# A change to a kernel

A Trainium2 kernel in raw Bass. Each change is traced through the code before it is run; then its result is given, and at the end why.

## The inputs

From the reference program:

~~~python
D_MODEL = 1024
BATCH = 1
SEQ = 512
DEPTH = 1
CHUNK = 64
HEAD_DIM = 64
SB_HEADS = 8
FOX_HEADS = 8
SB_WIDTH = SB_HEADS * HEAD_DIM
FOX_WIDTH = FOX_HEADS * HEAD_DIM
MIX_WIDTH = SB_WIDTH + FOX_WIDTH
FFN_HIDDEN = 2816
Q_BLOCK = 128
N_SUBLAYERS = 3
EPS = 1e-6
IN_COLS = 3 * SB_WIDTH + 4 * FOX_WIDTH + FOX_HEADS
kernel_name = 'hybrid_stickbreak_forgetting_macaron_block'
_drawn_inputs = setup_inputs
def setup_inputs(seed: int = 0) -> dict:
    key = jax.random.key(seed)
    ks = jax.random.split(key, 24)
    f32 = jnp.float32
    def nrm(k, shape, s):
        return jax.random.normal(k, shape, f32) * s
    def gain(k, shape):
        return 1.0 + 0.05 * jax.random.normal(k, shape, f32)
    d = D_MODEL
    return {
        'x': jax.random.normal(ks[0], (BATCH, SEQ, d), f32),
        'c': jax.random.normal(ks[1], (BATCH, d), f32),
        'w_ada': nrm(ks[2], (DEPTH, d, 3 * N_SUBLAYERS * d), 0.5 * d ** -0.5),
        'b_ada': nrm(ks[3], (DEPTH, 3 * N_SUBLAYERS * d), 0.02),
        'g_ffn1': gain(ks[4], (DEPTH, d)),
        'w_ffn1_up': nrm(ks[5], (DEPTH, d, 2 * FFN_HIDDEN), d ** -0.5),
        'w_ffn1_down': nrm(ks[6], (DEPTH, FFN_HIDDEN, d), FFN_HIDDEN ** -0.5),
        'g_mix': gain(ks[7], (DEPTH, d)),
        'w_in': nrm(ks[8], (DEPTH, d, IN_COLS), d ** -0.5),
        'b_forget': 2.0 + 0.5 * jax.random.normal(ks[9], (DEPTH, FOX_HEADS), f32),
        'g_fox_q': gain(ks[10], (DEPTH, HEAD_DIM)),
        'g_fox_k': gain(ks[11], (DEPTH, HEAD_DIM)),
        'g_sb_out': gain(ks[12], (DEPTH, SB_WIDTH)),
        'g_fox_out': gain(ks[13], (DEPTH, FOX_WIDTH)),
        'w_out': nrm(ks[14], (DEPTH, MIX_WIDTH, d), MIX_WIDTH ** -0.5),
        'g_ffn2': gain(ks[15], (DEPTH, d)),
        'w_ffn2_up': nrm(ks[16], (DEPTH, d, 2 * FFN_HIDDEN), d ** -0.5),
        'w_ffn2_down': nrm(ks[17], (DEPTH, FFN_HIDDEN, d), FFN_HIDDEN ** -0.5),
        'g_final': gain(ks[18], (d,)),
    }
def setup_inputs(seed=0):
    import zlib
    import numpy as np
    out = dict(_drawn_inputs(seed))
    spreads = {}
    factors = {'g_ffn1': 7.599,
     'g_mix': 3.992,
     'g_fox_q': 8.0,
     'g_fox_k': 8.0,
     'g_sb_out': 27.889,
     'g_fox_out': 42.478,
     'g_ffn2': 7.903}
    for name, (base, spread) in spreads.items():
        noise = np.random.default_rng([zlib.crc32(name.encode()), seed]).standard_normal(out[name].shape)
        drawn = base * np.exp(spread * noise) if base else spread * noise
        out[name] = __import__('jax').numpy.asarray(drawn.astype(out[name].dtype))
    for name, factor in factors.items():
        out[name] = (out[name] * factor).astype(out[name].dtype)
    return out
~~~

## The kernel

This version passes the check below. Parts that the changes do not touch are left out, as marked.

~~~python
from contextlib import ExitStack
import concourse.bass as bass
from concourse import mybir
ALU = mybir.AluOpType
ACT = mybir.ActivationFunctionType
F32 = mybir.dt.float32
F32R = mybir.dt.float32r
BF16 = mybir.dt.bfloat16
AX_X = mybir.AxisListType.X
EXP_LN_SET = "natural_log_exp_and_others"
P = 128
SEQ = 512
TB = SEQ // P
D = 1024
KC = D // P
FFN = 2816
FC = FFN // P
HD = 64
JOBS = 8
SBJ = 4
EPS = 1e-6
N_CONSTS = 17
NEG = -(2.0 ** 126)
WS = 1024
DOWN_PARTS = ((0, 8), (8, 8), (16, 6))
NAT_PARTS = ((0, 2), (2, 2), (4, 1), (5, 1)) + tuple((k, 2) for k in range(6, 22, 2))
NADA = 9 * KC
# ... lines 28 to 30 left out
T_MIX = T_DOWN1 + 3 * KC
N_MIX = 4 * 2 + 2 * JOBS + (JOBS - SBJ)
T_OUT = T_MIX + N_MIX
T_UP2 = T_OUT + KC
T_DOWN2 = T_UP2 + 2 * FC
N_TILES = T_DOWN2 + 2 * len(NAT_PARTS)
RAW = 4
SPLIT = 2
UNITS = (
# ... lines 40 to 45 left out
PT_BLOCKS = 13
ZERO_BLOCK = 11
def chunks():
    order = [("v", 0), ("q", 0), ("k", 0)]
    for j in range(JOBS):
        if j + 1 < JOBS:
            order += [("q", j + 1), ("k", j + 1)]
            if j + 1 >= SBJ:
                order.append(("g", j + 1))
        if j % 2 == 0 and j // 2 + 1 < 4:
            order.append(("v", j // 2 + 1))
    out, tile = [], T_MIX
    for kind, n in order:
        out.append((kind, n, {"v": 0, "q": 0, "k": 1, "g": 0}[kind], tile))
        tile += 2 if kind == "v" else 1
    assert tile == T_MIX + N_MIX
    return out
CHUNKS = chunks()
def mixer_steps():
    steps, norms, pending = [], [], []
    def flush():
        while pending:
            steps.append(("norm", pending.pop(0)))
    def square(kind, n, chunk=None):
        flush()
        norms.append((kind, n, chunk))
        steps.append(("square", len(norms) - 1))
        pending.append(len(norms) - 1)
    def proj(c, part, half):
        kind, n, _, tile = CHUNKS[c]
        steps.append(("proj", tile + part, c, half))
        flush()
        if half == 1:
            steps.append(("split", tile + part + SPLIT))
            if kind != "v" or part == 1:
                if kind in "qk" and n >= SBJ:
                    square(kind, n, c)
                else:
                    steps.append(("evac", c))
    def halves(c):
        return [(c, part, half) for part in range(2 if CHUNKS[c][0] == "v" else 1) for half in range(2)]
    for c in range(3):
        for item in halves(c):
            proj(*item)
    ahead = 3
    for j in range(JOBS):
        items = []
        while ahead < len(CHUNKS) and (CHUNKS[ahead][1] == (j // 2 + 1 if CHUNKS[ahead][0] == "v" else j + 1)
                                       and not (CHUNKS[ahead][0] == "v" and j % 2)):
            items += halves(ahead)
            ahead += 1
        per = -(-len(items) // 5)
        gaps = [items[g * per:(g + 1) * per] for g in range(5)]
        def gap(g):
            for item in gaps[g]:
                proj(*item)
            flush()
        steps += [("scores", j, 0), ("scores", j, 1)]
        if j:
            steps.append(("values", j - 1, 1))
            square("o", j - 1)
        steps.append(("weigh", j, 0))
        gap(0)
        steps += [("weigh", j, 1), ("exp", j, 0), ("turn", j, 0), ("scores", j, 2)]
        gap(1)
        steps += [("weigh", j, 2), ("exp", j, 1), ("turn", j, 1), ("scores", j, 3)]
        gap(2)
        steps += [("weigh", j, 3), ("exp", j, 2), ("turn", j, 2), ("scores", j, 4)]
        gap(3)
        steps += [("values", j, 0), ("weigh", j, 4), ("exp", j, 3), ("turn", j, 3)]
        gap(4)
        more = j + 1 < JOBS and j + 1 >= SBJ
        if more:
            steps.append(("decay", j + 1, 0))
        steps += [("exp", j, 4), ("turn", j, 4)]
        if more:
            steps.append(("decay", j + 1, 1))
    steps.append(("values", JOBS - 1, 1))
    square("o", JOBS - 1)
    flush()
    assert ahead == len(CHUNKS)
    return steps, norms
STEPS, NORMS = mixer_steps()
def hybrid_block_kernel(
    nc: bass.Bass, x, c, w_ada, b_ada, g_ffn1, w_ffn1_up, w_ffn1_down, g_mix, w_in, b_forget,
    g_fox_q, g_fox_k, g_sb_out, g_fox_out, w_out, g_ffn2, w_ffn2_up, w_ffn2_down, g_final, out,
):
    ctx = ExitStack()
    with ctx:
        def sem(name):
            return ctx.enter_context(nc.semaphore(name))
        slab = ctx.enter_context(nc.sbuf_tensor("slab", [P, 207 * 256], F32))
        top = [0]
        def size(shape, dt):
            n = 2 if dt == BF16 else 4
            for s in shape[1:]:
                n *= s
            return -(-n // 32) * 32
        def at(name, shape, dt, offset):
            return nc.alloc_sbuf_tensor_at(name, shape, dt, offset=slab_base + offset)
        def keep(name, shape, dt=F32):
            t = at(name, shape, dt, top[0])
            top[0] += size(shape, dt)
            return t
# ... lines 150 to 170 left out
        small = keep("small", [P, 32])
        tmp_a = keep("tmp_a", [P, 2, SEQ])
        tmp_b = keep("tmp_b", [P, 2, SEQ])
# ... lines 174 to 201 left out
        sig = keep("sig", [P, 2, SEQ])
# ... lines 203 to 208 left out
        bank = [ctx.enter_context(nc.psum_tensor(f"bank{i}", [P, SEQ], F32)) for i in range(8)]
# ... lines 210 to 228 left out
            sem("wf_split"), sem("wf_split_hi"), sem("f_logit"), sem("f_act"), sem("f_dve"))
        chunk_hi, qk_ready, v_ready = (
            sem("chunk_hi"), sem("qk_ready"), sem("v_ready"))
        g_copy, g_exp, g_plus, g_ready = sem("g_copy"), sem("g_exp"), sem("g_plus"), sem("g_ready")
        s_done, relu_done, abs_done, eneg_done, e_ready, scan_done, d_ready, p_ready_sb = (
            sem("s_done"), sem("relu_done"), sem("abs_done"), sem("eneg_done"), sem("e_ready"),
            sem("scan_done"), sem("d_ready"), sem("p_ready_sb"))
        even_scored = sem("even_scored")
        max_done, zf_ready, exp_done, inv_done, p_ready_fx = (
            sem("max_done"), sem("zf_ready"), sem("exp_done"), sem("inv_done"), sem("p_ready_fx"))
# ... lines 239 to 254 left out
        def col(row, n=1):
            return vcol[:, row:row + n]
        R_BADA, R_G = 0, (NADA, NADA + KC, NADA + 2 * KC)
        R_GO = NADA + 3 * KC
        R_C = R_GO + JOBS
        R_GQ, R_GK = R_C + KC, R_C + KC + 1
        def tile8(buf, slot, k=KC):
            return buf[:, slot, 0:WS].rearrange("p (k n) -> p k n", k=KC)[:, 0:k, :]
        def tile4(buf, slot):
            return buf[:, slot, :].rearrange("p (k n) -> p k n", k=4)
        def tile2(buf, slot):
            return buf[:, slot, :].rearrange("p (k n) -> p k n", k=2)
        def turned(u):
            if u in (0, 4):
                return [(u // 4, slice(3, 13, 3), slice(0, 4))]
            if u in (1, 3):
                return [(u // 3, slice(2, 9, 3), slice(0, 3)), (u // 3, slice(0, 1), slice(3, 4))]
            return [(0, slice(1, 5, 3), slice(0, 2)), (1, slice(1, 5, 3), slice(2, 4))]
        def blocks(b, which):
            return b[:].rearrange("p (b n) -> p b n", n=P)[:, which, :]
        def norm_of(what, j):
            return [n for n, e in enumerate(NORMS) if e[0:2] == (what, j)][0]
        def chunk_read(ci):
            what, n, _, _ = CHUNKS[ci]
            if what == "v":
                return v_ready, 2 * n + 2
            if what == "g":
                return g_copy, n - SBJ + 1
            if n < SBJ:
                return qk_ready, 2 * n + 1 + int(what == "k")
            return nrm_f32, norm_of(what, n) + 1
        def z_read(unit):
            return (d_ready, unit + 1) if unit < 5 * SBJ else (max_done, unit - 5 * SBJ + 1)
        def tile_used(t):
            half, n = divmod(t - T_DOWN2, len(NAT_PARTS))
            if half >= 0 and n == len(NAT_PARTS) - 1:
                return out_acc, TB * (half + 1)
            return w_used, t + 1 - max(half, 0)
        def stat_uses(until):
            n = 0
            for step in STEPS:
                n += step[0] in ("norm", "decay")
                if step == until:
                    return n
        block = ctx.enter_context(nc.Block())
        @block.gpsimd
        def _(pool):
            g = nc.gpsimd
            made = [0]
            def link(ins):
                made[0] += 1
                ins.then_inc(consts, 1)
                pool.wait_ge(consts, made[0])
            def select(buf, compare, fill, base, width):
                link(g.affine_select(out=buf[:], in_=buf[:], compare_op=compare, fill=fill, base=base,
                                     pattern=[[-1, width]], channel_multiplier=1))
# ... lines 311 to 333 left out
            def load_w(t, slot, dst, src, first=False):
                if not first:
                    sp.wait_ge(w_lo_done, t - RAW + 1)
                sp.dma_start(dst, src).then_inc(w_in_sem[slot], 16)
            def load_up(ffn, base, f, j, first=False):
                for half in range(2):
                    load_w(base + 2 * f + half, 2 * j + half, tile8(w_raw, 2 * j + half),
                           up_v[ffn][:, :, bass.ds(f * P + half * FFN, P)], first)
            def load_ada(a, slot, first=False):
                if not first:
                    sp.wait_ge(ada_red, a - 1)
                sp.dma_start(ada_w[:, slot, :, :], ada_v[:, :, bass.ds(a * P, P)]).then_inc(ada_in[slot], 16)
# ... lines 346 to 414 left out
        def _(pe):
            mm = nc.tensor.matmul
            def three(dst, wh, wl, xh, xl, start, stop, skip=False):
                mm(dst, wh, xh, start=start, stop=False, skip_group_check=skip)
                mm(dst, wh, xl, start=False, stop=False, skip_group_check=skip)
                return mm(dst, wl, xh, start=False, stop=stop, skip_group_check=skip)
            def split_ready(t):
                pe.wait_ge(w_lo_done, t + 1)
# ... lines 423 to 434 left out
            def sum_squares(s):
                pe.wait_ge(sq_added, KC * (s + 1))
                if s == 0:
                    pe.wait_ge(vec_cols, 1)
                mm(bank[6][:], ones[:, 0:1].broadcast_to([P, P]), ssum[:], start=True, stop=True).then_inc(sum_done, 1)
            def ada_column(a, slot, first=False):
                pe.wait_ge(ada_red, a + 1)
                if not first:
                    pe.wait_ge(ada_out, a - 1)
                mm(bank[4 + slot][:, 0:1], ada_acc[:, slot, :], ones[:], start=True, stop=True).then_inc(ada_col, 1)
# ... lines 445 to 474 left out
            def ffn_up(base, hid0, h0, with_ada):
                for j in range(2):
                    up_pair(base, j, j, hid0, h0, with_ada, True)
                with pe.Fori(1, FC // 2) as i:
                    for j in range(2):
                        up_pair(base, 2 * i + j, j, hid0, h0, with_ada, False)
# ... lines 481 to 508 left out
            for step in STEPS:
# ... lines 510 to 586 left out
                        last = three(bank[6][:, q0 * P:], vh, vl, ph, pl_, h == 0 and kb == 0,
                                     h == 1 and kb == TB - 1)
                    last.then_inc(pv_done, 1)
                elif kind == "norm":
                    m = step[1]
                    pe.wait_ge(nsq_done, m + 1)
                    if stats:
# ... lines 594 to 596 left out
                elif kind == "decay":
# ... lines 598 to 605 left out
                    stats += 1
            pe.wait_ge(nrm_lo, len(NORMS))
            with pe.Fori(0, KC // 4) as i:
                for j in range(4):
# ... lines 610 to 648 left out
        def _(act):
            a = nc.scalar.activation
            def split_hi(t, slot=None, raw=None, gate_used=True):
                s = t % SPLIT if slot is None else slot
                r = t % RAW if raw is None else raw
                act.wait_ge(w_in_sem[r], turns(t, r))
                if gate_used:
                    act.wait_ge(*(tile_used(t - SPLIT) if isinstance(t, int) else (w_used, t - SPLIT + 1)))
                a(w_hi[:, s, :], w_raw[:, r, :], ACT.Copy).then_inc(w_hi_done, 1)
            def turns(t, r):
                return 4 * t + 16 - 4 * r
# ... lines 660 to 671 left out
            def make_rstd(s):
                act.wait_ge(sum_done, s + 1)
                a(rstd[:], bank[6][:], ACT.Ln, bias=EPS, scale=1.0 / D).then_inc(ln_done, 1)
                act.wait_ge(ln_done, s + 1)
                a(rstd[:], rstd[:], ACT.Exp, scale=-0.5).then_inc(rstd_done, 1)
            def make_h(s):
                act.wait_ge(coef, s + 1)
                for k in range(KC):
                    n = KC * s + k
                    act.wait_ge(xn_done, n + 1)
                    if k >= 2:
                        act.wait_ge(h_done, n - 1)
                    a(tmp_b[:, k % 2, :], tmp_a[:, k % 2, :], ACT.Identity, scale=amp[:, k:k + 1],
                      bias=ada[:, 3 * KC * s + k:3 * KC * s + k + 1]).then_inc(h_full, 1)
                    act.wait_ge(h_full, n + 1)
                    a(h_hi[:, k, :], tmp_b[:, k % 2, :], ACT.Copy).then_inc(h_hi_done, 1)
            def ada_copy(n, slot):
                act.wait_ge(ada_col, n + 1)
                a(ada_raw[:, bass.ds(n, 1)], bank[4 + slot][:, 0:1], ACT.Copy).then_inc(ada_out, 1)
# ... lines 691 to 697 left out
            def up_chunk(base, f, j, hid0, with_ada):
                for half in range(2):
                    t = base + 2 * f + half
                    split_hi(t + SPLIT, half, (2 * j + half + SPLIT) % RAW)
                    if half == 0:
                        a(tmp_a[:, j, :], bank[j][:], ACT.Silu).then_inc(silu_done, 1)
                    if with_ada:
                        ada_copy(ADA0 + 2 * f + half, half)
                act.wait_ge(hid_f32, hid0 + f + 1)
                a(hid_hi[:, bass.ds(f, 1), :], tmp_b[:, j:j + 1, :], ACT.Copy).then_inc(hid_hi_done, 1)
            def ffn_up(base, hid0, with_ada):
                nc.scalar.preload_act_table_set("silu_and_others")
                for j in range(2):
                    up_chunk(base, j, j, hid0, with_ada)
                with act.Fori(1, FC // 2) as i:
                    for j in range(2):
                        up_chunk(base, 2 * i + j, j, hid0, with_ada)
# ... lines 715 to 745 left out
            for step in STEPS:
# ... lines 747 to 749 left out
                elif kind == "evac":
                    ci = step[1]
                    what, n, b, tile = CHUNKS[ci]
                    act.wait_ge(w_used, tile + (2 if what == "v" else 1))
                    if what == "v":
                        if n >= 2:
# ... lines 756 to 761 left out
                    elif what == "g":
                        act.wait_ge(g_copy, gates + 1)
                        a(sig[:, n % 2, :], sig[:, n % 2, :], ACT.Exp, scale=-1.0).then_inc(g_exp, 1)
                        gates += 1
                    else:
                        if n >= 2:
                            act.wait_ge(s_done, 5 * (n - 1))
                        a(qk_hi[:, n % 2, int(what == "k"), :], bank[b][:], ACT.Copy,
                          scale=0.125 if what == "q" else 1.0).then_inc(chunk_hi, 1)
                        n_hi += 1
                elif kind == "square":
# ... lines 773 to 776 left out
                    else:
                        act.wait_ge(w_used, CHUNKS[ci][3] + 1)
                    if m:
                        act.wait_ge(stat_done, stats)
                    else:
                        act.wait_ge(f_dve, 3)
                    a(ssum[:], bank[6 if what == "o" else CHUNKS[ci][2]][:], ACT.Square).then_inc(nsq_done, 1)
                elif kind == "norm":
                    m = step[1]
                    what, n, ci = NORMS[m]
                    stats += 1
                    act.wait_ge(stat_done, stats)
                    if m:
                        act.wait_ge(nrm_f32, m)
                    a(rstd[:], bank[7][:], ACT.Ln, bias=EPS).then_inc(stat_read, 1)
                    act.wait_ge(stat_read, stats)
                    a(rstd[:], rstd[:], ACT.Exp, scale=-0.5).then_inc(nrstd_done, 1)
                    if what == "o":
                        if n >= SBJ:
                            act.wait_ge(nrm_gated, n - SBJ + 1)
                        else:
                            act.wait_ge(nrm_f32, m + 1)
                        a(o_hi[:, n, :], nrm[:], ACT.Copy, scale=col(R_GO + n)).then_inc(nrm_hi, 1)
                    else:
                        act.wait_ge(nrm_f32, m + 1)
                        act.wait_ge(s_done, 5 * (n - 1))
                        a(qk_hi[:, n % 2, int(what == "k"), :], nrm[:], ACT.Copy,
                          scale=gq8[:] if what == "q" else col(R_GK)).then_inc(nrm_hi, 1)
                elif kind == "decay":
                    _, j, h = step
                    stats += 1
                    act.wait_ge(stat_done, stats)
                    if j > SBJ:
                        act.wait_ge(*z_read(5 * j - 1))
                    a(f_keys[:, h, :], bank[7][:], ACT.Copy).then_inc(stat_read, 1)
                elif kind == "weigh" and step[1] < SBJ:
                    unit = 5 * step[1] + step[2]
                    buf = tmp_a[:, unit % 2, :]
                    act.wait_ge(relu_done, unit + 1)
                    if unit >= 2:
                        act.wait_ge(scan_done, unit - 1)
                    a(buf, bank[2 + unit % 2][:], ACT.Abs).then_inc(abs_done, 1)
                    act.wait_ge(abs_done, unit + 1)
                    a(buf, buf, ACT.Exp, scale=-1.0).then_inc(eneg_done, 1)
                    act.wait_ge(eneg_done, unit + 1)
                    a(buf, buf, ACT.Ln, bias=1.0).then_inc(e_ready, 1)
                elif kind == "exp":
                    _, j, u = step
                    unit = 5 * j + u
                    buf = tmp_b[:, unit % 2, :]
                    if j < SBJ:
                        act.wait_ge(d_ready, unit + 1)
                        a(buf, buf, ACT.Exp).then_inc(p_ready_sb, 1)
                    else:
                        fx = unit - 5 * SBJ
                        act.wait_ge(zf_ready, fx + 1)
                        for s, (h, i, c0) in enumerate(UNITS[u]):
                            seg = buf[:, c0:c0 + (i + 1) * P]
                            last = a(seg, seg, ACT.Exp, bias=small[:, 4 * (unit % 2) + s:4 * (unit % 2) + s + 1],
                                     accum_out=small[:, 8 + 4 * (unit % 2) + s:9 + 4 * (unit % 2) + s])
                        last.then_inc(exp_done, 1)
                elif kind == "turn":
                    _, j, u = step
                    unit = 5 * j + u
                    act.wait_ge(t_done, unit + 1)
# ... lines 842 to 846 left out
            with act.Fori(0, KC // 4) as i:
                for j in range(4):
# ... lines 849 to 851 left out
                    act.wait_ge(sq_added, n + 2 * KC - 1)
                    a(tmp_a[:, j % 2:j % 2 + 1, :], xT[:, bass.ds(n, 1), :], ACT.Square).then_inc(sq_done, 1)
            make_rstd(2)
            make_h(2)
# ... lines 856 to 864 left out
            def square_out(i, tb):
                act.wait_ge(x3_done, TB * i + tb + 1)
                if TB * i + tb >= 2:
                    act.wait_ge(ssq_done, TB * i + tb - 1)
                a(tmp_b[:, tb % 2, :], x2_nat[:, tb, i * 512:(i + 1) * 512], ACT.Square,
                  accum_out=small[:, 16 + TB * i + tb:17 + TB * i + tb]).then_inc(ssq_done, 1)
            def down_tiles(i, parts):
                for n in parts:
                    t = T_DOWN2 + n + SPLIT
                    split_hi(len(NAT_PARTS) * i + t, t % SPLIT, t % RAW)
# ... lines 875 to 888 left out
        def _(dve):
            v = nc.vector
            def split_lo(t, slot=None, raw=None):
                s = t % SPLIT if slot is None else slot
                r = t % RAW if raw is None else raw
                dve.wait_ge(w_hi_done, t + 1)
                v.tensor_tensor(w_lo[:, s, :], w_raw[:, r, :], w_hi[:, s, :].bitcast(F32), ALU.subtract)\
                    .then_inc(w_lo_done, 1)
            def add_square(n, j):
                dve.wait_ge(sq_done, n + 1)
                dve.wait_ge(sq_added, n)
                v.tensor_tensor(ssum[:], ssum[:], tmp_a[:, j % 2, :], ALU.add).then_inc(sq_added, 1)
# ... lines 901 to 906 left out
            def ada_tile(n, slot, first=False):
                dve.wait_ge(ada_in[slot], 8 * n + 16 - 8 * slot)
                v.tensor_tensor(ada_w[:, slot, :, :], ada_w[:, slot, :, :],
                                cond[:].rearrange("p (k o) -> p k o", o=1).broadcast_to([P, KC, P]), ALU.mult)\
                    .then_inc(ada_prod, 1)
                dve.wait_ge(ada_prod, n + 1)
                if not first:
                    dve.wait_ge(ada_col, n - 1)
                v.tensor_reduce(ada_acc[:, slot, :], ada_w[:, slot, :, :].rearrange("p k n -> p n k"), AX_X, ALU.add)\
                    .then_inc(ada_red, 1)
# ... lines 917 to 924 left out
            def coefficients(s, lo, hi):
                dve.wait_ge(ada_out, hi)
                v.tensor_tensor(ada[:, lo:hi], ada_raw[:, lo:hi], col(R_BADA + lo, hi - lo), ALU.add)\
                    .then_inc(coef_dve, 1)
                dve.wait_ge(coef_dve, 2 + s)
                if s:
                    dve.wait_ge(h_full, KC * s)
                v.scalar_tensor_tensor(amp[:], ada[:, (3 * s + 1) * KC:(3 * s + 2) * KC], 1.0, col(R_G[s], KC),
                                       ALU.add, ALU.mult).then_inc(coef, 1)
            def normed(s):
                dve.wait_ge(rstd_done, s + 1)
                for k in range(KC):
                    n = KC * s + k
                    if k >= 2:
                        dve.wait_ge(h_full, n - 1)
                    v.tensor_tensor(tmp_a[:, k % 2, :], xT[:, k, :], rstd[:], ALU.mult).then_inc(xn_done, 1)
                    if k:
                        h_low(n - 1)
                h_low(KC * s + KC - 1)
            def h_low(n):
                k = n % KC
                dve.wait_ge(h_hi_done, n + 1)
                v.tensor_tensor(h_lo[:, k, :], tmp_b[:, k % 2, :], h_hi[:, k, :].bitcast(F32), ALU.subtract)\
                    .then_inc(h_done, 1)
# ... lines 949 to 965 left out
            def ffn_up(base, hid0, with_ada):
                for j in range(2):
                    up_chunk(base, j, j, hid0, with_ada, True, j == 0)
                with dve.Fori(1, FC // 2) as i:
                    for j in range(2):
                        up_chunk(base, 2 * i + j, j, hid0, with_ada, False)
# ... lines 972 to 985 left out
            with dve.Fori(0, 2) as i:
                for j in range(4):
# ... lines 988 to 999 left out
                    dve.wait_ge(sq_added, n + KC)
                    v.tensor_tensor(ssum[:], ssum[:], tmp_a[:, j % 2, :], ALU.add).then_inc(sq_added, 1)
            coefficients(1, 3 * KC, 6 * KC)
            normed(1)
            dve.wait_ge(mix_zero, 5)
            dve.wait_ge(f_act, 4)
            f_z, f_e = ssum[0:JOBS, :], nrm[0:JOBS, :]
            v.tensor_scalar(f_z, f_z, 0.0, None, ALU.min).then_inc(f_dve, 1)
            dve.wait_ge(f_dve, 1)
            v.tensor_scalar(gq8[:], col(R_GQ), 0.125, None, ALU.mult).then_inc(f_dve, 1)
            v.tensor_tensor_scan(f_e, f_z, f_e, 0.0, ALU.add, ALU.subtract).then_inc(f_dve, 1)
            dve.wait_ge(f_dve, 3)
            dve.wait_ge(f_act, 5)
            v.tensor_tensor(f_cum[32:32 + JOBS, :], f_e, f_cum[0:JOBS, :].bitcast(F32), ALU.subtract)\
                .then_inc(f_dve, 1)
            n_hi, v_count, gates = 0, 0, 0
            for step in STEPS:
                kind = step[0]
                if kind == "split":
                    split_lo(step[1])
                elif kind == "evac":
                    ci = step[1]
                    what, n, b, tile = CHUNKS[ci]
                    if what == "v":
                        for half in range(2):
                            n_hi += 1
                            dve.wait_ge(chunk_hi, n_hi)
                            dst = (n % 2, slice(4 * half, 4 * half + 4), slice(0, 3, 2))
                            v.tensor_tensor(v_lo[:, dst[0], dst[1], dst[2], :],
# ... lines 1029 to 1031 left out
                    elif what == "g":
                        dve.wait_ge(w_used, tile + 1)
                        if n >= SBJ + 2:
                            dve.wait_ge(nrm_gated, n - SBJ - 1)
                        v.tensor_copy(sig[:, n % 2, :], bank[b][:]).then_inc(g_copy, 1)
                        dve.wait_ge(g_copy, gates + 1)
                        dve.wait_ge(g_exp, gates + 1)
                        v.tensor_scalar(sig[:, n % 2, :], sig[:, n % 2, :], 1.0, None, ALU.add).then_inc(g_plus, 1)
                        dve.wait_ge(g_plus, gates + 1)
                        v.reciprocal(sig[:, n % 2, :], sig[:, n % 2, :]).then_inc(g_ready, 1)
                        gates += 1
                    else:
                        n_hi += 1
                        dve.wait_ge(chunk_hi, n_hi)
                        v.scalar_tensor_tensor(qk_lo[:, n % 2, int(what == "k"), :], bank[b][:],
                                               0.125 if what == "q" else 1.0,
                                               qk_hi[:, n % 2, int(what == "k"), :].bitcast(F32),
                                               ALU.mult, ALU.subtract).then_inc(qk_ready, 1)
                elif kind == "norm":
                    m = step[1]
                    what, n, ci = NORMS[m]
                    dve.wait_ge(nrstd_done, m + 1)
# ... lines 1054 to 1060 left out
                    if what == "o":
                        if n >= SBJ:
                            dve.wait_ge(g_ready, n - SBJ + 1)
                            v.tensor_tensor(nrm[:], nrm[:], sig[:, n % 2, :], ALU.mult).then_inc(nrm_gated, 1)
                            dve.wait_ge(nrm_gated, n - SBJ + 1)
                        dve.wait_ge(nrm_hi, m + 1)
                        v.scalar_tensor_tensor(o_lo[:, n, :], nrm[:], col(R_GO + n), o_hi[:, n, :].bitcast(F32),
                                               ALU.mult, ALU.subtract).then_inc(nrm_lo, 1)
                    else:
                        dve.wait_ge(nrm_hi, m + 1)
                        v.scalar_tensor_tensor(qk_lo[:, n % 2, int(what == "k"), :], nrm[:],
                                               gq8[:] if what == "q" else col(R_GK),
                                               qk_hi[:, n % 2, int(what == "k"), :].bitcast(F32),
                                               ALU.mult, ALU.subtract).then_inc(nrm_lo, 1)
                elif kind == "weigh":
                    _, j, u = step
                    unit = 5 * j + u
                    zb, buf = bank[2 + unit % 2], tmp_b[:, unit % 2, :]
                    dve.wait_ge(s_done, unit + 1)
                    if unit >= 2:
                        dve.wait_ge(t_done, unit - 1)
                    if j < SBJ:
                        v.tensor_scalar(buf, zb[:], 0.0, None, ALU.max).then_inc(relu_done, 1)
                        dve.wait_ge(relu_done, unit + 1)
                        dve.wait_ge(e_ready, unit + 1)
                        for h, i, c0 in UNITS[u]:
                            n = (i + 1) * P
                            back = slice(c0 + n - 1, c0 - 1 if c0 else None, -1)
                            last = v.tensor_tensor_scan(buf[:, back], tmp_a[:, unit % 2, back], buf[:, back],
                                                        0.0, ALU.add, ALU.add)
                        last.then_inc(scan_done, 1)
                        dve.wait_ge(scan_done, unit + 1)
                        v.tensor_tensor(buf, zb[:], buf, ALU.subtract).then_inc(d_ready, 1)
                    else:
                        fx = unit - 5 * SBJ
                        if u == 0:
                            dve.wait_ge(stat_read, stat_uses(("decay", j, 1)))
                        if fx >= 2:
                            dve.wait_ge(exp_done, fx - 1)
                        s0 = 4 * (unit % 2)
                        for s, (h, i, c0) in enumerate(UNITS[u]):
# ... lines 1102 to 1105 left out
                        last.then_inc(max_done, 1)
                        dve.wait_ge(max_done, fx + 1)
                        ns = len(UNITS[u])
                        v.tensor_scalar(small[:, s0:s0 + ns], small[:, s0:s0 + ns], -1.0, None, ALU.mult)\
                            .then_inc(zf_ready, 1)
                elif kind == "exp" and step[1] >= SBJ:
                    _, j, u = step
                    unit = 5 * j + u
                    fx = unit - 5 * SBJ
                    buf, s0, ns = tmp_b[:, unit % 2, :], 8 + 4 * (unit % 2), len(UNITS[u])
                    dve.wait_ge(exp_done, fx + 1)
                    v.reciprocal(small[:, s0:s0 + ns], small[:, s0:s0 + ns]).then_inc(inv_done, 1)
                    dve.wait_ge(inv_done, fx + 1)
                    for s, (h, i, c0) in enumerate(UNITS[u]):
                        seg = buf[:, c0:c0 + (i + 1) * P]
                        last = v.tensor_scalar(seg, seg, small[:, s0 + s:s0 + s + 1], None, ALU.mult)
                    last.then_inc(p_ready_fx, 1)
                elif kind == "turn":
                    _, j, u = step
                    unit = 5 * j + u
                    dve.wait_ge(pt_hi_done, unit + 1)
# ... lines 1127 to 1154 left out
            def finish(i, tb):
                dve.wait_ge(out_acc, TB * i + tb + 1)
                if i:
                    dve.wait_ge(x3_done, TB * i + tb - 1)
                elif tb >= 2:
                    dve.wait_ge(x3_done, tb - 1)
                v.tensor_tensor(tmp_a[:, tb % 2, :], bank[tb][:], gate_row[:, i * 512:(i + 1) * 512], ALU.mult)\
                    .then_inc(scaled, 1)
                dve.wait_ge(scaled, TB * i + tb + 2)
                half = x2_nat[:, tb, i * 512:(i + 1) * 512]
                v.tensor_tensor(half, tmp_a[:, tb % 2, :], half, ALU.add).then_inc(x3_done, 1)
# ... lines 1166 to 1183 left out
_INS = ["x", "c", "w_ada", "b_ada", "g_ffn1", "w_ffn1_up", "w_ffn1_down", "g_mix", "w_in", "b_forget", "g_fox_q",
        "g_fox_k", "g_sb_out", "g_fox_out", "w_out", "g_ffn2", "w_ffn2_up", "w_ffn2_down", "g_final"]
_OUTS = [((1, SEQ, D), "float32")]
def kernel(**inputs):
# ... lines 1188 to 1193 left out
    for name in _INS:
        a = _np.ascontiguousarray(inputs[name])
        arrays[f"in_{name}_dram"] = a
        args.append(nc.dram_tensor(f"in_{name}_dram", a.shape, _mybir.dt.from_np(a.dtype), kind="ExternalInput").ap())
    for i, (shape, dtype) in enumerate(_OUTS):
        dt = _mybir.dt.from_np(_np.dtype(dtype))
        args.append(nc.dram_tensor(f"out_{i}_dram", shape, dt, kind="ExternalOutput").ap())
# ... lines 1201 to 1204 left out
~~~

## The check

Each version is built for the chip and then run in the instruction-level simulator with its race detector on. The run must end, and the outputs must be finite and agree with the reference within bounds. A version can fail by a data race, a semaphore race, a deadlock, NaN or inf, wrong values, a read of memory that it has not written, or a refusal by the build. The simulator fills memory that was never written with NaN and refuses most reads of bytes that still belong to an earlier tile. The race detector takes semaphore waits and drains, with what follows from them, as order. Queue order serves between TensorE's matmuls and transposes, except in the row-tile case below; on another engine it does not order a compute instruction's write after an earlier compute instruction's read, whatever the distance. It also counts as data races, when nothing orders them, two engines on one PSUM bank and 32-partition quadrant, reads included; two matmuls from different row tiles of one tiling mode into one bank and quadrant; and two Pool instructions in which different Q7 cores both read or both write the same 16 partitions, the cores being counted from each operand's start partition. A wait on an engine's compute instruction covers its earlier compute instructions. Most reads of SBUF or PSUM bytes last written under another tensor's name are refused, padding included.

## Change 1, to the kernel above

~~~diff
--- before.py
+++ after.py
@@ -47,84 +47,81 @@
 ZERO_BLOCK = 11
 def chunks():
     order = [("v", 0), ("q", 0), ("k", 0)]
-    for j in range(JOBS):
-        if j + 1 < JOBS:
-            order += [("q", j + 1), ("k", j + 1)]
-            if j + 1 >= SBJ:
-                order.append(("g", j + 1))
-        if j % 2 == 0 and j // 2 + 1 < 4:
-            order.append(("v", j // 2 + 1))
+    order += [("q", 1), ("k", 1), ("v", 1), ("q", 2), ("k", 2), ("q", 3), ("k", 3), ("v", 2), ("q", 4), ("k", 4),
+              ("g", 4), ("q", 5), ("k", 5), ("g", 5), ("q", 6), ("k", 6), ("v", 3), ("q", 7), ("k", 7), ("g", 6),
+              ("g", 7)]
     out, tile = [], T_MIX
     for kind, n in order:
-        out.append((kind, n, {"v": 0, "q": 0, "k": 1, "g": 0}[kind], tile))
+        out.append((kind, n, {"v": 0, "q": 0, "k": 1, "g": n % 2}[kind], tile))
         tile += 2 if kind == "v" else 1
     assert tile == T_MIX + N_MIX
     return out
 CHUNKS = chunks()
 def mixer_steps():
-    steps, norms, pending = [], [], []
-    def flush():
-        while pending:
-            steps.append(("norm", pending.pop(0)))
-    def square(kind, n, chunk=None):
-        flush()
+    steps, norms, chains, evacs = [], [], [], []
+    def tick():
+        if evacs:
+            steps.append(evacs.pop(0))
+        if chains:
+            steps.append(chains[0].pop(0))
+            if not chains[0]:
+                chains.pop(0)
+    def head_norm(kind, n, chunk=None):
+        m = len(norms)
         norms.append((kind, n, chunk))
-        steps.append(("square", len(norms) - 1))
-        pending.append(len(norms) - 1)
-    def proj(c, part, half):
+        chains.append([("square", m), ("stat", m), ("scale", m), ("part", m)])
+    queue = [(c, part, half) for c, chunk in enumerate(CHUNKS)
+             for part in range(2 if chunk[0] == "v" else 1) for half in range(2)]
+    at_start = 8
+    def proj():
+        c, part, half = queue.pop(0)
         kind, n, _, tile = CHUNKS[c]
         steps.append(("proj", tile + part, c, half))
-        flush()
         if half == 1:
             steps.append(("split", tile + part + SPLIT))
             if kind != "v" or part == 1:
                 if kind in "qk" and n >= SBJ:
-                    square(kind, n, c)
+                    head_norm(kind, n, c)
                 else:
-                    steps.append(("evac", c))
-    def halves(c):
-        return [(c, part, half) for part in range(2 if CHUNKS[c][0] == "v" else 1) for half in range(2)]
-    for c in range(3):
-        for item in halves(c):
-            proj(*item)
-    ahead = 3
-    for j in range(JOBS):
-        items = []
-        while ahead < len(CHUNKS) and (CHUNKS[ahead][1] == (j // 2 + 1 if CHUNKS[ahead][0] == "v" else j + 1)
-                                       and not (CHUNKS[ahead][0] == "v" and j % 2)):
-            items += halves(ahead)
-            ahead += 1
-        per = -(-len(items) // 5)
-        gaps = [items[g * per:(g + 1) * per] for g in range(5)]
-        def gap(g):
-            for item in gaps[g]:
-                proj(*item)
-            flush()
-        steps += [("scores", j, 0), ("scores", j, 1)]
-        if j:
+                    evacs.append(("evac", c))
+    total = len(queue)
+    for _ in range(at_start):
+        proj()
+        tick()
+    tick()
+    units = [(j, u) for j in range(JOBS) for u in range(5)]
+    for p, (j, u) in enumerate(units):
+        before = units[p - 1] if p else None
+        due = min(total, at_start + PACE * (p + 1) // 10)
+        steps.append(("scores", j, u))
+        if u == 1 and j:
             steps.append(("values", j - 1, 1))
-            square("o", j - 1)
-        steps.append(("weigh", j, 0))
-        gap(0)
-        steps += [("weigh", j, 1), ("exp", j, 0), ("turn", j, 0), ("scores", j, 2)]
-        gap(1)
-        steps += [("weigh", j, 2), ("exp", j, 1), ("turn", j, 1), ("scores", j, 3)]
-        gap(2)
-        steps += [("weigh", j, 3), ("exp", j, 2), ("turn", j, 2), ("scores", j, 4)]
-        gap(3)
-        steps += [("values", j, 0), ("weigh", j, 4), ("exp", j, 3), ("turn", j, 3)]
-        gap(4)
-        more = j + 1 < JOBS and j + 1 >= SBJ
-        if more:
-            steps.append(("decay", j + 1, 0))
-        steps += [("exp", j, 4), ("turn", j, 4)]
-        if more:
-            steps.append(("decay", j + 1, 1))
-    steps.append(("values", JOBS - 1, 1))
-    square("o", JOBS - 1)
-    flush()
-    assert ahead == len(CHUNKS)
+            head_norm("o", j - 1)
+        if u == 4:
+            steps.append(("values", j, 0))
+        steps.append(("prep", j, u))
+        if total - len(queue) < due:
+            proj()
+        if before:
+            steps.append(("turn",) + before)
+        tick()
+        steps.append(("sum", j, u))
+        if before:
+            steps.append(("unload",) + before)
+        steps.append(("exp", j, u))
+        while total - len(queue) < due:
+            proj()
+            tick()
+        if u == 4 and SBJ <= j + 1 < JOBS:
+            steps += [("decay", j + 1, 0), ("decay", j + 1, 1)]
+        tick()
+    steps += [("turn",) + units[-1], ("unload",) + units[-1], ("values", JOBS - 1, 1)]
+    head_norm("o", JOBS - 1)
+    while chains or evacs:
+        tick()
+    assert not queue
     return steps, norms
+PACE = 13
 STEPS, NORMS = mixer_steps()
 def hybrid_block_kernel(
     nc: bass.Bass, x, c, w_ada, b_ada, g_ffn1, w_ffn1_up, w_ffn1_down, g_mix, w_in, b_forget,
@@ -229,7 +226,7 @@
             sem("wf_split"), sem("wf_split_hi"), sem("f_logit"), sem("f_act"), sem("f_dve"))
         chunk_hi, qk_ready, v_ready = (
             sem("chunk_hi"), sem("qk_ready"), sem("v_ready"))
-        g_copy, g_exp, g_plus, g_ready = sem("g_copy"), sem("g_exp"), sem("g_plus"), sem("g_ready")
+        g_copy, g_exp, g_ln, g_ready = sem("g_copy"), sem("g_exp"), sem("g_ln"), sem("g_ready")
         s_done, relu_done, abs_done, eneg_done, e_ready, scan_done, d_ready, p_ready_sb = (
             sem("s_done"), sem("relu_done"), sem("abs_done"), sem("eneg_done"), sem("e_ready"),
             sem("scan_done"), sem("d_ready"), sem("p_ready_sb"))
@@ -293,7 +290,7 @@
         def stat_uses(until):
             n = 0
             for step in STEPS:
-                n += step[0] in ("norm", "decay")
+                n += step[0] in ("stat", "decay")
                 if step == until:
                     return n
         block = ctx.enter_context(nc.Block())
@@ -587,7 +584,7 @@
                         last = three(bank[6][:, q0 * P:], vh, vl, ph, pl_, h == 0 and kb == 0,
                                      h == 1 and kb == TB - 1)
                     last.then_inc(pv_done, 1)
-                elif kind == "norm":
+                elif kind == "stat":
                     m = step[1]
                     pe.wait_ge(nsq_done, m + 1)
                     if stats:
@@ -762,6 +759,10 @@
                     elif what == "g":
                         act.wait_ge(g_copy, gates + 1)
                         a(sig[:, n % 2, :], sig[:, n % 2, :], ACT.Exp, scale=-1.0).then_inc(g_exp, 1)
+                        act.wait_ge(g_exp, gates + 1)
+                        a(sig[:, n % 2, :], sig[:, n % 2, :], ACT.Ln, bias=1.0).then_inc(g_ln, 1)
+                        act.wait_ge(g_ln, gates + 1)
+                        a(sig[:, n % 2, :], sig[:, n % 2, :], ACT.Exp, scale=-1.0).then_inc(g_ready, 1)
                         gates += 1
                     else:
                         if n >= 2:
@@ -781,9 +782,8 @@
                     else:
                         act.wait_ge(f_dve, 3)
                     a(ssum[:], bank[6 if what == "o" else CHUNKS[ci][2]][:], ACT.Square).then_inc(nsq_done, 1)
-                elif kind == "norm":
+                elif kind == "stat":
                     m = step[1]
-                    what, n, ci = NORMS[m]
                     stats += 1
                     act.wait_ge(stat_done, stats)
                     if m:
@@ -791,6 +791,9 @@
                     a(rstd[:], bank[7][:], ACT.Ln, bias=EPS).then_inc(stat_read, 1)
                     act.wait_ge(stat_read, stats)
                     a(rstd[:], rstd[:], ACT.Exp, scale=-0.5).then_inc(nrstd_done, 1)
+                elif kind == "part":
+                    m = step[1]
+                    what, n, ci = NORMS[m]
                     if what == "o":
                         if n >= SBJ:
                             act.wait_ge(nrm_gated, n - SBJ + 1)
@@ -809,7 +812,7 @@
                     if j > SBJ:
                         act.wait_ge(*z_read(5 * j - 1))
                     a(f_keys[:, h, :], bank[7][:], ACT.Copy).then_inc(stat_read, 1)
-                elif kind == "weigh" and step[1] < SBJ:
+                elif kind == "prep" and step[1] < SBJ:
                     unit = 5 * step[1] + step[2]
                     buf = tmp_a[:, unit % 2, :]
                     act.wait_ge(relu_done, unit + 1)
@@ -820,22 +823,22 @@
                     a(buf, buf, ACT.Exp, scale=-1.0).then_inc(eneg_done, 1)
                     act.wait_ge(eneg_done, unit + 1)
                     a(buf, buf, ACT.Ln, bias=1.0).then_inc(e_ready, 1)
-                elif kind == "exp":
+                elif kind == "prep":
                     _, j, u = step
                     unit = 5 * j + u
                     buf = tmp_b[:, unit % 2, :]
-                    if j < SBJ:
-                        act.wait_ge(d_ready, unit + 1)
-                        a(buf, buf, ACT.Exp).then_inc(p_ready_sb, 1)
-                    else:
-                        fx = unit - 5 * SBJ
-                        act.wait_ge(zf_ready, fx + 1)
-                        for s, (h, i, c0) in enumerate(UNITS[u]):
-                            seg = buf[:, c0:c0 + (i + 1) * P]
-                            last = a(seg, seg, ACT.Exp, bias=small[:, 4 * (unit % 2) + s:4 * (unit % 2) + s + 1],
-                                     accum_out=small[:, 8 + 4 * (unit % 2) + s:9 + 4 * (unit % 2) + s])
-                        last.then_inc(exp_done, 1)
-                elif kind == "turn":
+                    fx = unit - 5 * SBJ
+                    act.wait_ge(zf_ready, fx + 1)
+                    for s, (h, i, c0) in enumerate(UNITS[u]):
+                        seg = buf[:, c0:c0 + (i + 1) * P]
+                        last = a(seg, seg, ACT.Exp, bias=small[:, 4 * (unit % 2) + s:4 * (unit % 2) + s + 1],
+                                 accum_out=small[:, 8 + 4 * (unit % 2) + s:9 + 4 * (unit % 2) + s])
+                    last.then_inc(exp_done, 1)
+                elif kind == "exp" and step[1] < SBJ:
+                    unit = 5 * step[1] + step[2]
+                    act.wait_ge(d_ready, unit + 1)
+                    a(tmp_b[:, unit % 2, :], tmp_b[:, unit % 2, :], ACT.Exp).then_inc(p_ready_sb, 1)
+                elif kind == "unload":
                     _, j, u = step
                     unit = 5 * j + u
                     act.wait_ge(t_done, unit + 1)
@@ -1012,7 +1015,7 @@
             dve.wait_ge(f_act, 5)
             v.tensor_tensor(f_cum[32:32 + JOBS, :], f_e, f_cum[0:JOBS, :].bitcast(F32), ALU.subtract)\
                 .then_inc(f_dve, 1)
-            n_hi, v_count, gates = 0, 0, 0
+            n_hi = 0
             for step in STEPS:
                 kind = step[0]
                 if kind == "split":
@@ -1033,13 +1036,7 @@
                         dve.wait_ge(w_used, tile + 1)
                         if n >= SBJ + 2:
                             dve.wait_ge(nrm_gated, n - SBJ - 1)
-                        v.tensor_copy(sig[:, n % 2, :], bank[b][:]).then_inc(g_copy, 1)
-                        dve.wait_ge(g_copy, gates + 1)
-                        dve.wait_ge(g_exp, gates + 1)
-                        v.tensor_scalar(sig[:, n % 2, :], sig[:, n % 2, :], 1.0, None, ALU.add).then_inc(g_plus, 1)
-                        dve.wait_ge(g_plus, gates + 1)
-                        v.reciprocal(sig[:, n % 2, :], sig[:, n % 2, :]).then_inc(g_ready, 1)
-                        gates += 1
+                        v.tensor_scalar(sig[:, n % 2, :], bank[b][:], -80.0, None, ALU.max).then_inc(g_copy, 1)
                     else:
                         n_hi += 1
                         dve.wait_ge(chunk_hi, n_hi)
@@ -1047,7 +1044,7 @@
                                                0.125 if what == "q" else 1.0,
                                                qk_hi[:, n % 2, int(what == "k"), :].bitcast(F32),
                                                ALU.mult, ALU.subtract).then_inc(qk_ready, 1)
-                elif kind == "norm":
+                elif kind == "scale":
                     m = step[1]
                     what, n, ci = NORMS[m]
                     dve.wait_ge(nrstd_done, m + 1)
@@ -1063,6 +1060,10 @@
                             dve.wait_ge(g_ready, n - SBJ + 1)
                             v.tensor_tensor(nrm[:], nrm[:], sig[:, n % 2, :], ALU.mult).then_inc(nrm_gated, 1)
                             dve.wait_ge(nrm_gated, n - SBJ + 1)
+                elif kind == "part":
+                    m = step[1]
+                    what, n, ci = NORMS[m]
+                    if what == "o":
                         dve.wait_ge(nrm_hi, m + 1)
                         v.scalar_tensor_tensor(o_lo[:, n, :], nrm[:], col(R_GO + n), o_hi[:, n, :].bitcast(F32),
                                                ALU.mult, ALU.subtract).then_inc(nrm_lo, 1)
@@ -1072,7 +1073,7 @@
                                                gq8[:] if what == "q" else col(R_GK),
                                                qk_hi[:, n % 2, int(what == "k"), :].bitcast(F32),
                                                ALU.mult, ALU.subtract).then_inc(nrm_lo, 1)
-                elif kind == "weigh":
+                elif kind == "prep":
                     _, j, u = step
                     unit = 5 * j + u
                     zb, buf = bank[2 + unit % 2], tmp_b[:, unit % 2, :]
@@ -1081,16 +1082,6 @@
                         dve.wait_ge(t_done, unit - 1)
                     if j < SBJ:
                         v.tensor_scalar(buf, zb[:], 0.0, None, ALU.max).then_inc(relu_done, 1)
-                        dve.wait_ge(relu_done, unit + 1)
-                        dve.wait_ge(e_ready, unit + 1)
-                        for h, i, c0 in UNITS[u]:
-                            n = (i + 1) * P
-                            back = slice(c0 + n - 1, c0 - 1 if c0 else None, -1)
-                            last = v.tensor_tensor_scan(buf[:, back], tmp_a[:, unit % 2, back], buf[:, back],
-                                                        0.0, ALU.add, ALU.add)
-                        last.then_inc(scan_done, 1)
-                        dve.wait_ge(scan_done, unit + 1)
-                        v.tensor_tensor(buf, zb[:], buf, ALU.subtract).then_inc(d_ready, 1)
                     else:
                         fx = unit - 5 * SBJ
                         if u == 0:
@@ -1108,7 +1099,21 @@
                         ns = len(UNITS[u])
                         v.tensor_scalar(small[:, s0:s0 + ns], small[:, s0:s0 + ns], -1.0, None, ALU.mult)\
                             .then_inc(zf_ready, 1)
-                elif kind == "exp" and step[1] >= SBJ:
+                elif kind == "sum" and step[1] < SBJ:
+                    _, j, u = step
+                    unit = 5 * j + u
+                    zb, buf = bank[2 + unit % 2], tmp_b[:, unit % 2, :]
+                    dve.wait_ge(relu_done, unit + 1)
+                    dve.wait_ge(e_ready, unit + 1)
+                    for h, i, c0 in UNITS[u]:
+                        n = (i + 1) * P
+                        back = slice(c0 + n - 1, c0 - 1 if c0 else None, -1)
+                        last = v.tensor_tensor_scan(buf[:, back], tmp_a[:, unit % 2, back], buf[:, back],
+                                                    0.0, ALU.add, ALU.add)
+                    last.then_inc(scan_done, 1)
+                    dve.wait_ge(scan_done, unit + 1)
+                    v.tensor_tensor(buf, zb[:], buf, ALU.subtract).then_inc(d_ready, 1)
+                elif kind == "sum":
                     _, j, u = step
                     unit = 5 * j + u
                     fx = unit - 5 * SBJ
@@ -1120,7 +1125,7 @@
                         seg = buf[:, c0:c0 + (i + 1) * P]
                         last = v.tensor_scalar(seg, seg, small[:, s0 + s:s0 + s + 1], None, ALU.mult)
                     last.then_inc(p_ready_fx, 1)
-                elif kind == "turn":
+                elif kind == "unload":
                     _, j, u = step
                     unit = 5 * j + u
                     dve.wait_ge(pt_hi_done, unit + 1)
~~~

### Trace

1. The diff, hunk by hunk.
- `chunks()`: new order, g6 and g7 move to the end; a g chunk uses `bank[n % 2]`.
- `mixer_steps()`: norms become chains square/stat/scale/part advanced by `tick()`; evacs are deferred to ticks; projections are paced by `PACE = 13`; new kinds prep, sum, unload.
- `g_plus` becomes `g_ln`.
- `stat_uses` and the PE norm branch use "stat".
- ACT g evac: Exp, Ln, Exp on `sig`, incrementing `g_ready`.
- ACT norm splits into stat and part (`rstd`, `nrm`, `o_hi`, `qk_hi`).
- ACT weigh becomes prep; the fox Exp moves to prep; turn becomes unload.
- DVE drops counters; the g evac is a `max(-80)` from `bank[b]` into `sig`.
- DVE norm splits into scale and part; weigh into prep and sum; turn becomes unload.

2. Chunk table. A v chunk takes 4 projection steps and the others 2, so `total` = 16 + 32 + 8 = 56. Cumulative ends: v0 4, q0 6, k0 8, q1 10, k1 12, v1 16, q2 18, k2 20, q3 22, k3 24, v2 28, q4 30, k4 32, g4 34, q5 36, k5 38, g5 40, q6 42, k6 44, v3 48, q7 50, k7 52, g6 54, g7 56. The g order 4, 5, 6, 7 still matches `gates` and `g_copy, n - SBJ + 1`.

3. Pacing. `due = 8 + 13(p+1)//10` gives, for p = 0 to 36: 9, 10, 11, 13, 14, 15, 17, 18, 19, 21, 22, 23, 24, 26, 27, 28, 30, 31, 32, 34, 35, 36, 37, 39, 40, 41, 43, 44, 45, 47, 48, 49, 50, 52, 53, 54, 56. Each unit has a tick after the first projection, one after a second projection if any, and a last tick.

4. SB `qk_hi` slot reuse. `act.wait_ge(s_done, 5 * (n - 1))`. Is the wait met by scores that precede it? q2 completes at p=7 and needs 5, with 8 issued. q3 completes at p=10 and needs 10, with 11 issued. k3 is evacuated at p=12, before scores(3,0) at p=15. All are met.

5. Chains.
- O0, O1, O2 start at p=6, 11, 16. With three ticks at p=16, O2 runs square, stat and scale there, and q4 (projection 30) is queued behind it.
- p17: O2.part, Q4.square. p18 (k4 done): Q4.stat, Q4.scale. p19 (projections 33, 34): Q4.part, evac g4 with K4.square, then decay(4,0), decay(4,1), K4.stat.
- p20: the order is scores(4,0), prep(4,0), projection 35, turn(3,4), tick with K4.scale, and the last tick with K4.part.

6. Does scores(4,0) need K4.part, which now follows it? It reads `qk_hi[:, 0, 1]` and `qk_lo[:, 0, 1]`, written by part(K4). The PE scores branch is left out, so its wait is not quoted; only the printed ACT and DVE lines are followed. The passing schedule flushed every norm before the job's scores. The data dependence exists in either form, with two cases.
- PE waits for K4's part (`nrm_lo` or similar). On DVE, prep(4,0) begins with `dve.wait_ge(s_done, unit + 1)`, which is 21, and it sits before scale(K4) and part(K4) in the DVE stream. ACT part needs `nrm_f32, m + 1`, produced in DVE scale(K4). So PE waits on DVE part, DVE is held on `s_done` 21, and that increment belongs to scores(4,0). This is a cycle.
- PE has no such wait. Then scores(4,0) reads that slot ahead of the later write and sees k2's data, and the read by scores(4,1) is unordered with that write.

7. Is something met earlier? At p=19, projection 33 is g4 half 0 into `bank[0]` (4 % 2). Q4.scale ran at the last tick of p18, so the read of `bank[0]` precedes it in step order. Projection 31 (k4) goes to `bank[1]`, last used by k3 or v2, both evacuated by then. Projection 29 (q4, p16) follows evac v2: v2 ends at 28 at p=15 and is evacuated on that tick. For SB chunks the evac comes at the tick directly after the closing projection, before any further projection. No cycle arises on banks 0 and 1 before p=20.

8. `bank[7]` and `ssum` order at p19. The step order is K4.square, decay 0, decay 1, K4.stat. ACT square waits `stat_done, stats`, which covers Q4.stat. ACT decay waits `stat_done` for its PE instruction, and PE decay needs earlier `stat_read`s by the printed pattern. PE stat waits `nsq_done, m + 1`, issued earlier on ACT. `stat_uses` counts stat and decay in step order, matching the ACT `stats`. The counts agree.

9. `rstd` and `nrm` across chains. Chains run strictly one after another. ACT stat(m) waits `nrm_f32, m` before it overwrites `rstd`. The `nrm` overwrite in scale sits in left-out lines and follows part(m-1) on DVE, which waits `nrm_hi`. O0.square at p6 follows values(0,1) in step order. Does values(1,0) at p9 overwrite `bank[6]` too soon? O0.scale ran at p6 or p7, ahead of it. O2.scale ran at p16, ahead of values(3,0) at p19.

10. SB unit pipeline. Unit p: scores(p), prep(p), turn(p-1), sum(p), unload(p-1), exp(p).
- DVE prep waits `t_done, unit - 1`, meaning turn(p-2), issued in unit p-1.
- ACT Abs waits `relu_done, unit + 1` and `scan_done, unit - 1`, so the DVE read of `bank[2 + unit % 2]` is done first.
- The final subtract follows `scan_done`, which follows `e_ready`, so the two engines never share the bank.
- `z_read(p-2)` is `d_ready` p-1, from sum(p-2), earlier in order.
- values(j,0) at u=4 follows unload(j,2) from the u=3 unit; values(j-1,1) at u=1 follows unload(j-1,4).
These waits are all satisfiable for p = 0 to 19.

11. Gate path. exp(-ln(1 + exp(-g))) equals the sigmoid, and the clamp at -80 bounds exp at e^80, finite in fp32. Each ACT instruction waits on the one before through `g_exp` and `g_ln`. The removed DVE block took with it only waits on `g_copy`, `g_exp` and `g_plus`, which no longer have a DVE consumer. DVE `tensor_scalar` has one PSUM input and writes SBUF, which is legal. Evac g4 at p19 has no `nrm_gated` wait, since 4 < SBJ + 2.

12. Later places, briefly. The chains lag further after p20. O3 is queued at p21, and Q5 (36 at p21) and K5 (38 at p23) queue behind it: p21 O3.square and stat, p22 scale and part, p23 three Q5 steps, p24 Q5.part and K5.square. K5 is again unfinished at scores(5,0) at p25. The same fault recurs there but is not reached first.

13. Weighing. Units 0 to 19 close on the printed waits. At p=20 the last two steps of the K4 norm come after scores(4,0) and prep(4,0) in every stream. `chunk_read` shows that this kernel gates norm consumers by counted semaphores indexed with `norm_of`. With PE gated on K4's part, the printed `dve.wait_ge(s_done, unit + 1)` closes the cycle on every schedule. A race on `qk_hi` is the lesser alternative, applying only if PE is ungated. The forecast is a deadlock at scores(4,0).

Verdict before the run: it deadlocks (chance of passing: 3 in 100).

### Result

The version deadlocked.

~~~text
DeadlockException: Deadlock detected!
simulate(): machine quiescent with 7 timeline(s) still parked — deadlock:
  Core 0: DVE waits for PE, PE waits for DVE.
  The program has branches, so an instruction said to be still to come may never run.
  Core 0: DVE is stuck at I-6449 (EventSemaphore, just before kernel.py:1094): s_done (Sem154) is 20 and must be >= 21. PE I-2456 (Matmult, kernel.py:551) would add 1, but comes 4 instructions after I-2452, where PE is stuck; 19 more instructions would add to it.
  Core 0: PE is stuck at I-2452 (EventSemaphore, just before kernel.py:415): nrm_lo (Sem179) is 4 and must be >= 5. DVE I-6464 (TensorScalarPtr, kernel.py:1072) would add 1, but comes 10 instructions after I-6449, where DVE is stuck; 11 more instructions would add to it.
  Core 0: PL is stuck at I-7204 (EventSemaphore, just after kernel.py:327): barrier_Pool_Activation_PE_DVE_SP_gather (Sem96) is 0 and must be >= 4. SP I-7201 (Drain, just after kernel.py:409) would add 1, but comes 84 instructions after I-515, where SP is stuck; 3 more instructions would add to it.
  Core 0: ACT is stuck at I-4914 (Activation, kernel.py:834): zf_ready (Sem164) is 0 and must be >= 1. DVE I-6452 (TensorScalarPtr, kernel.py:1100) would add 1, but comes 3 instructions after I-6449, where DVE is stuck; 19 more instructions would add to it.
  Core 0: SP is stuck at I-515 (DMACopy, kernel.py:334): w_lo_done (Sem115) is 87 and must be >= 88. DVE I-6472 (TensorTensor, kernel.py:898) would add 1, but comes 17 instructions after I-6449, where DVE is stuck; 44 more instructions would add to it.
~~~

## Trying a fix

Step 6 found it: PE's `nrm_lo` 4, needing 5, is K4's part; DVE's `s_done` 20, needing 21, is scores(4,0). Consumers must follow their chain steps; likewise projection 39 (g5, `bank[1]`) precedes K5's scale and projection 45 (v3, `bank[0]`) Q6's. Selective ticks preserve the pacing.

~~~diff
--- before.py
+++ after.py
@@ -67,4 +67,7 @@
             if not chains[0]:
                 chains.pop(0)
+    def settle(kind, wanted):
+        while any(s[0] == kind and wanted(norms[s[1]]) for chain in chains for s in chain):
+            tick()
     def head_norm(kind, n, chunk=None):
         m = len(norms)
@@ -76,5 +79,6 @@
     def proj():
         c, part, half = queue.pop(0)
-        kind, n, _, tile = CHUNKS[c]
+        kind, n, b, tile = CHUNKS[c]
+        settle("scale", lambda e: e[2] is not None and CHUNKS[e[2]][2] == b)
         steps.append(("proj", tile + part, c, half))
         if half == 1:
@@ -94,4 +98,5 @@
         before = units[p - 1] if p else None
         due = min(total, at_start + PACE * (p + 1) // 10)
+        settle("part", lambda e: e[0:2] == ("k", j))
         steps.append(("scores", j, u))
         if u == 1 and j:
~~~

K4's scale and part now precede scores(4,0) in every stream, and K7's last three steps precede scores(7,0). Before g5 and v3 enter their banks, K5's and Q6's scales are placed. Recounted to the end, gates precede their O scales, and O5's scale precedes g7's evac. The left-out projection wait, likely taken from `chunk_read`, and the fox units beyond p=20, which have not yet run, are the remaining risks. Chance of passing: 80 in 100.

The patched version deadlocked.

~~~text
DeadlockException: Deadlock detected!
simulate(): machine quiescent with 42 timeline(s) still parked — deadlock:
  core 0 I-2767: parked on DeviceAcquire { device: Engine { engine: PE, component: WAIT_STAGE }, role: OTHER, parts: DeviceParts { mask: 65535, mode: 0 } }
  core 0 I-2767: parked on SemWait { wait: SyncWait { sync_type: semaphore, id: 176, ant_name: Some("nrm_f32"), wait_mode: sem_ge_imm, wait_value: Some(11), wait_reg: None }, receive_overhead_ns: 29 }
  core 0 I-2768: parked on DeviceAcquire { device: Engine { engine: PE, component: WAIT_STAGE }, role: OTHER, parts: DeviceParts { mask: 65535, mode: 0 } }
  core 0 I-2769: parked on DeviceAcquire { device: Engine { engine: PE, component: WAIT_STAGE }, role: OTHER, parts: DeviceParts { mask: 65535, mode: 0 } }
[cut]
~~~

### A second try, on top of the first

The first fault is gone, its cause right; the patch fell short. The message, cut, shows PE waiting for `nrm_f32` 11, and `norm_of` puts K6 at index 10, so the 11th is K6's scale. The DVE v evac splits two halves of a chunk, with two `chunk_hi` counts, so a v chunk likely fills both `bank[0]` and `bank[1]`. v3 starts at p=28 with projection 45. `settle` looked only for table bank 0, so it placed Q6's stat and scale, while K6's square, stat and scale came later. PE cannot reach K6's stat while that projection waits. Change 1's order puts v3 right behind k6, with lagging chains. The repair must settle both banks before a v chunk; the guard in `proj()` is where that is known. v1 and v2 follow chunks already evacuated.

~~~diff
--- before.py
+++ after.py
@@ -80,5 +80,5 @@
         c, part, half = queue.pop(0)
         kind, n, b, tile = CHUNKS[c]
-        settle("scale", lambda e: e[2] is not None and CHUNKS[e[2]][2] == b)
+        settle("scale", lambda e: e[2] is not None and (kind == "v" or CHUNKS[e[2]][2] == b))
         steps.append(("proj", tile + part, c, half))
         if half == 1:
~~~

At p=28 the ticks now place Q6's stat, scale and part and K6's square, stat and scale before projection 45. K6's part needs `s_done` 25, reached by scores(4,4) at p=24. Recounted onward, q7, k7, g6 and g7 find their banks read, and `nrm_gated` 1 and 2 precede the g6 and g7 evacs. The risk is a left-out wait, or a race that the deadlock hid after p=28. Chance of passing: 82 in 100.

The patched version passed the check.

The pass confirms that the order built by both patches is met to the end. That a v chunk fills both banks was a guess at left-out lines; the pass supports it, but no run shows which v3 projection held the wait. The patch cures the fault: ticks add step order and no wait is loosened. It gives up some deferral at p=20, 23, 28 and 35. No run tested the g5 guard alone, and the patched version was not run on a chip.

## Why change 1 failed

The rule comes from the code: PE, ACT and DVE each walk `STEPS` in the same order, so a wait can never be met when its increment stands behind another engine's wait for something that the waiting engine does only later. Before the change `flush()` emitted each q and k norm before the job's scores, so the same waits were met.

The second fault obeys the same rule over a bank: a projection that waits for the scale of a q or k chunk in its bank may not be placed before that chunk's stat, since the stat matmul then stands behind it on PE.

A chip would hang too (not run): the Trainium skill, "Debugging Trainium Hangs", names unsatisfiable semaphore waits as a cause of hangs.

The trace in hindsight. Steps 5 and 6 decided it. The PE wait stood in left-out lines; step 6 guessed `nrm_lo`, and the message confirms it, which rules out the race alternative. Step 7 left open "`bank[1]`, last used by k3 or v2": if a v chunk uses both banks, as the second try inferred and the pass supports, the last user is v2, which follows k3; the step's conclusion holds. Step 1 is wrong that g7 moves to the end: g7 was already last, and the chunks that move are v3 and g6. Steps 8, 9 and 10 rested partly on left-out PE and DVE waits; PE standing at the `nrm_lo` wait of scores(4,0), and DVE and ACT each at the first wait of prep(4,0), with `s_done` at 20, show that the waits in the steps up to the end of p=19 were met. The recurrence at p25 in step 12 was not run, and step 12 missed an earlier place, projection 39 (g5) at p23, and later ones, among them v3. In the patched version K5.part falls at p23, ahead of scores(5,0).

To carry over. When a change defers producer steps into a paced queue of a step list that several engines walk in order, count the ticks by hand. Where a producer step now comes after the step that waits on it, check that nothing in front of it on its own engine, and nothing it needs, waits for later work of the waiting engine, above all where deferred chains queue behind one another. Count the steps that free a buffer too, for every bank that the next user fills.
